# A change to a kernel

A Trainium2 kernel in Tile. Each change is traced through the code before it is run; then its result is given, and at the end why.

## The inputs

From the reference program:

~~~python
D_MODEL = 2048
BATCH = 1
SEQ = 256
DEPTH = 1
NUM_MIXERS = 2
N_GLA_LAYERS = (DEPTH + NUM_MIXERS - 1) // NUM_MIXERS
N_GDN_LAYERS = DEPTH // NUM_MIXERS
EPS = 1e-6
CHUNK = 64
PLE_DIM = 256
D_FF = ((8 * D_MODEL + 3 * 256 - 1) // (3 * 256)) * 256
GLA_HEADS = 4
GLA_DK = D_MODEL // (2 * GLA_HEADS)
GLA_DV = D_MODEL // GLA_HEADS
GLA_KEY_DIM = GLA_HEADS * GLA_DK
GLA_VAL_DIM = GLA_HEADS * GLA_DV
GLA_GATE_RANK = 16
GLA_GATE_NORM = 16.0
GLA_PROJ = 2 * GLA_KEY_DIM + 2 * GLA_VAL_DIM + 2 * GLA_GATE_RANK
GDN_QK_HEADS = D_MODEL // 128
GDN_V_HEADS = 2 * GDN_QK_HEADS
GDN_DK = 128
GDN_DV = 128
GDN_KEY_DIM = GDN_QK_HEADS * GDN_DK
GDN_VAL_DIM = GDN_V_HEADS * GDN_DV
GDN_CONV_DIM = 2 * GDN_KEY_DIM + GDN_VAL_DIM
CONV_W = 5
GDN_PROJ = GDN_CONV_DIM + GDN_VAL_DIM + 4 * GDN_V_HEADS
HEAD_DIM = 64
A_HEADS = 8
A_WIDTH = A_HEADS * HEAD_DIM
CHUNK_2 = 128
B_WIDTH = 768
CONV_WIDTH = 3
DILATION_PATTERNS = ((128, 1), (512, 4), (2048, 16))
D_FF_2 = 4 * D_MODEL
def setup_inputs(seed=0):
    out = dict(first_inputs(seed))
    for name, value in second_inputs(seed + 1).items():
        if name != "x":
            out[name + "_2"] = value
    return out
def setup_inputs(seed=0):
    import zlib
    import numpy as np
    out = dict(_drawn_inputs(seed))
    spreads = {}
    factors = {'ple_norm': 5.79,
     'attn_norm_2': 2.733,
     'q_norm_2': 44.828,
     'k_norm_2': 42.734,
     'mlp_norm_2': 11.393,
     'sgu_b_2': 4.743}
    for name, (base, spread) in spreads.items():
        noise = np.random.default_rng([zlib.crc32(name.encode()), seed]).standard_normal(out[name].shape)
        drawn = base * np.exp(spread * noise) if base else spread * noise
        out[name] = __import__('jax').numpy.asarray(drawn.astype(out[name].dtype))
    for name, factor in factors.items():
        out[name] = (out[name] * factor).astype(out[name].dtype)
    return out
~~~

## The kernel

This version passes the check below.

~~~python
from collections import deque
from contextlib import ExitStack
import concourse.bass as bass
import concourse.tile as tile
from concourse import mybir
from concourse._compat import with_exitstack
from concourse.masks import make_identity
F32 = mybir.dt.float32
F32R = mybir.dt.float32r
BF16 = mybir.dt.bfloat16
I32 = mybir.dt.int32
U8 = mybir.dt.uint8
AF = mybir.ActivationFunctionType
ALU = mybir.AluOpType
AX = mybir.AxisListType
PSUM = bass.MemoryType.PSUM
P = 128
T = 256
D = 2048
DFF = 5632
DFF2 = 8192
EPS = 1e-6
NEG = -1.0e30
LOOKAHEAD = 4
RAW_BUFS = 6
WAIT = 1
class Act:
    def __init__(self, nkt):
        self.nkt = nkt
        self.tiles = {}
        self.ready = [False] * nkt
@with_exitstack
def block_kernel(
    ctx: ExitStack,
    tc: tile.TileContext,
    x, p, mixer_norm, gla_w_in, gla_w_gate_up, gla_b_gate, gla_out_norm, gla_w_out,
    ffn_norm, ffn_w_in, ffn_w_out, ple_norm, ple_w_gate, ple_w_proj, final_norm,
    attn_norm_2, w_in_2, sgu_w_2, sgu_b_2, conv_w_2, q_norm_2, k_norm_2, w_out_2,
    mlp_norm_2, w_mlp_in_2, w_mlp_out_2, out,
):
    nc = tc.nc
    x, p, out = x[0], p[0, 0], out[0]
    gla_w_in, gla_w_out = gla_w_in[0], gla_w_out[0]
    ffn_w_in, ffn_w_out = ffn_w_in[0], ffn_w_out[0]
    ple_w_gate, ple_w_proj = ple_w_gate[0], ple_w_proj[0]
    w_in_2, w_out_2 = w_in_2[0], w_out_2[0]
    w_mlp_in_2, w_mlp_out_2 = w_mlp_in_2[0], w_mlp_out_2[0]
    const = ctx.enter_context(tc.tile_pool(name="const", bufs=1))
    small = ctx.enter_context(tc.tile_pool(name="small", bufs=20))
    slots = ctx.enter_context(tc.tile_pool(name="slots", bufs=31))
    rawp = ctx.enter_context(tc.tile_pool(name="rawp", bufs=RAW_BUFS))
    whp = ctx.enter_context(tc.tile_pool(name="whp", bufs=LOOKAHEAD + 1))
    wlp = ctx.enter_context(tc.tile_pool(name="wlp", bufs=LOOKAHEAD + 1))
    accp = ctx.enter_context(tc.tile_pool(name="accp", bufs=4, space=PSUM))
    auxp = ctx.enter_context(tc.tile_pool(name="auxp", bufs=4, space=PSUM))
    act = nc.scalar.activation
    vtt = nc.vector.tensor_tensor
    vts = nc.vector.tensor_scalar
    stt = nc.vector.scalar_tensor_tensor
    def slot(name, shape=(P, 1024), dtype=F32):
        return slots.tile(list(shape), dtype, tag="s", name=name)
    def aux(name="aux"):
        return auxp.tile([P, 512], F32, tag="aux", name=name)
    def sm(n, name="smt"):
        return small.tile([P, 64], F32, tag="sm", name=name)[:, 0:n]
    def a_tile(a, kt, part):
        key = (kt // 4, part)
        if key not in a.tiles:
            a.tiles[key] = slot(f"xt{'hl'[part]}", dtype=F32R)
        return a.tiles[key]
    def a_ap(a, kt, n, part):
        o = (kt % 4) * T
        return a_tile(a, kt, part)[:, o:o + n * T]
    def a_lhs(a, kt, tt, part):
        o = (kt % 4) * T + tt * P
        return a.tiles[kt // 4, part][:, o:o + P]
    def split_to(a, kt, n, src, gain=None):
        hi, lo = a_ap(a, kt, n, 0), a_ap(a, kt, n, 1)
        if gain is None:
            act(hi, src, AF.Copy)
            vtt(lo, src, hi.bitcast(F32), op=ALU.subtract)
        else:
            act(hi, src, AF.Copy, scale=gain)
            stt(lo, src, gain, hi.bitcast(F32), op0=ALU.mult, op1=ALU.subtract)
        for k in range(kt, kt + n):
            a.ready[k] = True
    def transposes(kt, n, src):
        pt = aux("trp")
        for i in range(n):
            for tt in range(2):
                o = i * T + tt * P
                nc.tensor.transpose(pt[:, o:o + P], src(kt + i, tt), ident)
        return pt
    def split_pair(a, kt, n, pt, gains=None):
        if gains is None:
            split_to(a, kt, n, pt[:, 0:n * T])
        else:
            for i in range(n):
                split_to(a, kt + i, 1, pt[:, i * T:(i + 1) * T], gains[kt + i])
    def transpose_pair(a, kt, n, src, gains=None):
        split_pair(a, kt, n, transposes(kt, n, src), gains)
    chunks = []
    state = {"load": 0, "split": 0, "tick": 0, "credit": 0}
    deferred = deque()
    bg = ([], [])
    def defer(delay, fn):
        deferred.append((state["tick"] + delay, fn))
    def step_bg():
        done = False
        for lane in bg:
            for g in list(lane):
                try:
                    if next(g) != WAIT:
                        done = True
                        break
                except StopIteration:
                    lane.remove(g)
                    done = True
                    break
        return done
    def run_deferred(force=False):
        done = False
        while deferred and (force or deferred[0][0] <= state["tick"]):
            _, fn = deferred.popleft()
            fn()
            done = True
            if force:
                break
        return done
    def need(cond):
        while not cond():
            if not run_deferred(True) and not step_bg():
                raise AssertionError("nothing left that would make the data")
    def tick(n):
        state["tick"] += 1
        run_deferred()
        state["credit"] += n
        if state["credit"] >= 512:
            state["credit"] = 0
            step_bg()
    units = []
    def unit(segs, kts, a, evac, pre=None):
        n = sum(s[2] for s in segs)
        u = {"n": n, "a": a, "evac": evac, "chunks": [], "pre": pre}
        for i in range(0, len(kts), 2):
            c = {"segs": segs, "n": n, "kts": kts[i:i + 2]}
            u["chunks"].append(len(chunks))
            chunks.append(c)
        units.append(u)
    def emit_load(i):
        c = chunks[i]
        n = c["n"]
        raw = rawp.tile([P, 2, 512], F32, tag="raw", name="raw")
        o = 0
        r0 = c["kts"][0][1]
        for w, c0, wd in c["segs"]:
            nc.sync.dma_start(
                out=raw[:, :, o:o + wd],
                in_=w[r0:r0 + 2 * P, c0:c0 + wd].rearrange("(a q) n -> q a n", q=P),
            )
            o += wd
        c["raw"] = raw
    def emit_split(i):
        c = chunks[i]
        n = c["n"]
        raw = c.pop("raw")
        hi = whp.tile([P, 2, 512], F32R, tag="wh", name="wh")
        lo = wlp.tile([P, 2, 512], F32R, tag="wl", name="wl")
        act(hi[:, :, 0:n], raw[:, :, 0:n], AF.Copy)
        vtt(lo[:, :, 0:n], raw[:, :, 0:n], hi[:, :, 0:n].bitcast(F32), op=ALU.subtract)
        c["hi"], c["lo"] = hi, lo
    def advance(i):
        while state["split"] < min(i + 1, len(chunks)):
            while state["load"] < min(state["split"] + RAW_BUFS, len(chunks)):
                if state["load"] in before_load:
                    load_x_block(before_load[state["load"]])
                emit_load(state["load"])
                state["load"] += 1
            emit_split(state["split"])
            state["split"] += 1
    def run_unit(u):
        n, a = u["n"], u["a"]
        if u["pre"] is not None:
            u["pre"]()
        acc = [accp.tile([P, 512], F32, tag="acc", name="acc") for _ in range(2)]
        nch = len(u["chunks"])
        for ci, i in enumerate(u["chunks"]):
            c = chunks[i]
            for kt, _ in c["kts"]:
                need(lambda: a.ready[kt])
            advance(i + min(LOOKAHEAD, 1 + i // 2))
            hi, lo = c.pop("hi"), c.pop("lo")
            nk = len(c["kts"])
            order = [(j, tt) for j in range(nk) for tt in range(2)]
            if i == len(chunks) - 1:
                order = [(j, tt) for tt in range(2) for j in range(nk)]
            for j, tt in order:
                    kt = c["kts"][j][0]
                    first = ci == 0 and j == 0
                    last = ci == nch - 1 and j == nk - 1
                    o = acc[tt][:, 0:n]
                    nc.tensor.matmul(o, lhsT=a_lhs(a, kt, tt, 0), rhs=hi[:, j, 0:n],
                                     start=first, stop=False)
                    nc.tensor.matmul(o, lhsT=a_lhs(a, kt, tt, 0), rhs=lo[:, j, 0:n],
                                     start=False, stop=False)
                    nc.tensor.matmul(o, lhsT=a_lhs(a, kt, tt, 1), rhs=hi[:, j, 0:n],
                                     start=False, stop=last)
            if ci < nch - 1:
                tick(n)
        u["evac"]([t[:, 0:n] for t in acc])
        tick(n)
    def rsqrt_mean(ss, n, inv):
        m, s, y, t, r = (sm(n, nm) for nm in ("rm", "rs", "ry", "rt", "rr"))
        vts(m, ss, inv, EPS, op0=ALU.mult, op1=ALU.add)
        act(s, m, AF.Sqrt)
        nc.vector.reciprocal(y, s)
        vtt(t, y, y, op=ALU.mult)
        vtt(t, t, m, op=ALU.mult)
        vts(t, t, -0.5, 1.5, op0=ALU.mult, op1=ALU.add)
        vtt(r, y, t, op=ALU.mult)
        return r
    def sumsq(src, ss_col):
        act(junk[:, 0:src.shape[-1]], src, AF.Square, accum_out=ss_col)
    def token_scale(ss, nb):
        s = sm(2, "ssum")
        nc.vector.tensor_reduce(
            s, ss.rearrange("q (t b) -> q t b", b=nb), axis=AX.X, op=ALU.add)
        return rsqrt_mean(s, 2, 1.0 / D)
    hs = {}
    def h_ap(tt, c, w=512):
        return hs[tt, c // 2][:, (c % 2) * 512:(c % 2) * 512 + w]
    def h_src(kt, tt):
        return hs[tt, kt // 8][:, (kt % 8) * P:(kt % 8 + 1) * P]
    def defer_block(a, c, src, gains, late=0):
        defer(2 + late, lambda: transpose_pair(a, 4 * c, 2, src, gains))
        defer(3 + late, lambda: transpose_pair(a, 4 * c + 2, 2, src, gains))
    ctx.enter_context(tc.manual_schedule())
    ident = const.tile([P, P], F32, name="ident")
    junk2 = const.tile([P, 512], F32, name="junk2")
    junk = const.tile([P, 512], F32, name="junk")
    vec = const.tile([P, P], F32, name="vec")
    mixg = const.tile([P, 16], F32, name="mixg")
    nc.vector.memset(junk[:, 0:1], 1.0)
    act(junk[:, 1:2], junk[:, 0:1], AF.Sqrt)
    make_identity(nc, ident)
    mrow = slot("mrow")
    nc.scalar.dma_start(out=mrow[0:16, 0:P], in_=mixer_norm[0].rearrange("(a q) -> a q", q=P))
    xs = {}
    for tt in range(2):
        for hf in range(2):
            xs[tt, hf] = slot("xs")
    def load_x_block(c):
        for tt in range(2):
            nc.sync.dma_start(
                out=xs[tt, c // 2][:, (c % 2) * 512:(c % 2 + 1) * 512],
                in_=x[tt * P:(tt + 1) * P, c * 512:(c + 1) * 512])
    load_x_block(0)
    before_load = {1: 1, 2: 2, 4: 3}
    wg = [slot("wg") for _ in range(2)]
    wgr = [slot("wgr", dtype=F32R) for _ in range(2)]
    vrow = slot("vrow")
    r = 0
    for z in range(2):
        nc.gpsimd.memset(wg[z][0:96, :], 0.0)
        for i in range(3):
            b = i * 32 + z * 16
            nc.gpsimd.dma_start(out=wg[z][b:b + 16, :], in_=gla_w_gate_up[0, z])
    for v in (ffn_norm, ple_norm, attn_norm_2, mlp_norm_2):
        nc.gpsimd.dma_start(out=vrow[r:r + 16, 0:P], in_=v[0].rearrange("(a q) -> a q", q=P))
        r += 16
    nc.gpsimd.dma_start(out=vrow[64:80, 0:P], in_=gla_b_gate[0].rearrange("z (a q) -> (z a) q", q=P))
    nc.gpsimd.dma_start(out=vrow[80:84, 0:P], in_=gla_out_norm[0].rearrange("(a q) -> a q", q=P))
    nc.gpsimd.dma_start(out=vrow[84:92, 0:P], in_=sgu_b_2[0])
    for i in range(2):
        nc.gpsimd.dma_start(out=vrow[92:93, i * 64:(i + 1) * 64], in_=q_norm_2)
        nc.gpsimd.dma_start(out=vrow[93:94, i * 64:(i + 1) * 64], in_=k_norm_2)
    nc.gpsimd.dma_start(out=vrow[94:112, 0:P], in_=conv_w_2[0].rearrange("i (a q) -> (i a) q", q=P))
    G_FFN = [vec[:, k:k + 1] for k in range(0, 16)]
    G_PLE = [vec[:, k:k + 1] for k in range(16, 32)]
    G_ATT = [vec[:, k:k + 1] for k in range(32, 48)]
    G_MLP = [vec[:, k:k + 1] for k in range(48, 64)]
    B_GATE = [vec[:, k:k + 1] for k in range(64, 80)]
    G_OUT = [vec[:, 80 + k % 4:81 + k % 4] for k in range(16)]
    SGU_B = vec[:, 84:92]
    GQ, GK = vec[:, 92:93], vec[:, 93:94]
    CONV = [[vec[:, 94 + i * 6 + k:95 + i * 6 + k] for k in range(6)] for i in range(3)]
    gqk = const.tile([P, 1], F32, name="gqk")
    def transpose_consts():
        pt = aux("vt")
        nc.tensor.transpose(pt[:, 0:112], vrow[0:112, 0:P], ident[0:112, 0:112])
        nc.vector.tensor_copy(vec[:, 0:112], pt[:, 0:112])
        vts(gqk, GQ, GK, 0.125, op0=ALU.mult, op1=ALU.mult)
    x_a = Act(16)
    o_a = Act(16)
    f_a = Act(16)
    G_MIX = [mixg[:, k:k + 1] for k in range(16)]
    pt = aux("mt")
    nc.tensor.transpose(pt[:, 0:16], mrow[0:16, 0:P], ident[0:16, 0:16])
    nc.vector.tensor_copy(mixg, pt[:, 0:16])
    def x_src(kt, tt):
        return xs[tt, kt // 8][:, (kt % 8) * P:(kt % 8 + 1) * P]
    ss_x = sm(8, "ssx")
    def x_steps():
        def squares(c):
            for tt in range(2):
                src = xs[tt, c // 2][:, (c % 2) * 512:(c % 2 + 1) * 512]
                col = ss_x[:, tt * 4 + c:tt * 4 + c + 1]
                if tt == 0:
                    sumsq(src, col)
                else:
                    stt(junk2, src, 1.0, src, op0=ALU.mult, op1=ALU.mult, accum_out=col)
        pts = [transposes(2 * k, 2, x_src) for k in range(2)]
        split_pair(x_a, 0, 1, pts[0], G_MIX)
        advance(0)
        split_to(x_a, 1, 1, pts[0][:, T:2 * T], G_MIX[1])
        split_pair(x_a, 2, 2, pts[1], G_MIX)
        yield
        for k in range(2, 8):
            transpose_pair(x_a, 2 * k, 2, x_src, G_MIX)
            if k % 2:
                squares(k // 2 - 1)
            yield
        squares(3)
        st["r_x"] = token_scale(ss_x, 4)
        xs.clear()
        transpose_consts()
        yield
    st = {}
    qT = [slot("qT") for _ in range(2)]
    kT = [slot("kT") for _ in range(2)]
    TF, TP = {}, {}
    have = set()
    stgs = {}
    lrs = const.tile([P, 192], F32R, name="lrs")
    lrT = const.tile([96, T], F32R, name="lrT")
    def evac_qk(parts):
        def f(acc):
            need(lambda: "r_x" in st)
            r_x = st["r_x"]
            stg = slot("stg")
            n = sum(w for _, _, w in parts)
            for tt in range(2):
                act(stg[:, tt * 512:tt * 512 + n], acc[tt], AF.Copy, scale=r_x[:, tt:tt + 1])
            if parts[0][0] == "lr":
                for tt in range(2):
                    b = tt * 96
                    raw = stg[:, tt * 512:tt * 512 + 32]
                    for c in (0, 64):
                        nc.vector.tensor_copy(lrs[:, b + c:b + c + 32], raw)
                    vtt(lrs[:, b + 32:b + 64], raw, lrs[:, b:b + 32].bitcast(F32), op=ALU.subtract)
            def tr(kind, f0, o):
                def g():
                    if kind == "lr":
                        ptl = aux("lrt")
                        for tt in range(2):
                            nc.tensor.transpose(ptl[0:96, tt * P:(tt + 1) * P],
                                                lrs[:, tt * 96:(tt + 1) * 96].bitcast(F32), ident)
                        nc.scalar.copy(lrT, ptl[0:96, 0:T])
                        st["lrT"] = lrT
                    else:
                        ptq = aux("qkt")
                        for i in range(2):
                            for tt in range(2):
                                b = tt * 512 + o + i * P
                                nc.tensor.transpose(ptq[:, i * T + tt * P:i * T + (tt + 1) * P],
                                                    stg[:, b:b + P], ident)
                        dst = (qT if kind == "q" else kT)[f0 // 512]
                        d0 = (f0 % 512) // P * T
                        if kind == "q":
                            act(dst[:, d0:d0 + 512], ptq, AF.Copy, scale=0.0625)
                        else:
                            nc.vector.tensor_copy(dst[:, d0:d0 + 512], ptq)
                    have.add((kind, f0))
                return g
            o = 0
            for j, (kind, f0, w) in enumerate(parts):
                if kind != "lr":
                    stgs[kind, f0] = (stg, o)
                defer((5 if parts[0] == ("k", 0, 256) else 3) + j, tr(kind, f0, o))
                o += w
        return f
    vs = {}
    def evac_v(c):
        def f(acc):
            for tt in range(2):
                if (tt, c // 2) not in vs:
                    vs[tt, c // 2] = [slot("v", dtype=F32R) for _ in range(2)]
                vh, vl = (t[:, (c % 2) * 512:(c % 2 + 1) * 512] for t in vs[tt, c // 2])
                sc = st["r_x"][:, tt:tt + 1]
                act(vh, acc[tt], AF.Copy, scale=sc)
                stt(vl, acc[tt], sc, vh.bitcast(F32), op0=ALU.mult, op1=ALU.subtract)
            have.add(("v", c))
        return f
    sil = {}
    def evac_og(c):
        def f(acc):
            s = slot("sil")
            for tt in range(2):
                act(s[:, tt * 512:(tt + 1) * 512], acc[tt], AF.Silu, scale=st["r_x"][:, tt:tt + 1])
            sil[c] = s
        return f
    def gla_gate(hp):
        while "lrT" not in st or "wgr" not in st:
            yield WAIT
        while hp == 1 and ("begun", 0) not in st:
            yield WAIT
        ab = []
        for z in range(2):
            g = slot("TF")
            TF[z, hp] = g
            a = slot("ab")
            ab.append(a)
            for hf in range(2):
                pg = aux("gk")
                for i in range(2):
                    dl = hp * 4 + hf * 2 + i
                    nc.tensor.matmul(pg[:, i * T:(i + 1) * T], lhsT=wgr[z][0:96, dl * P:(dl + 1) * P],
                                     rhs=st["lrT"], start=True, stop=True)
                for i in range(2):
                    o = (hf * 2 + i) * T
                    b = B_GATE[z * 8 + hp * 4 + hf * 2 + i]
                    act(a[:, o:o + T], pg[:, i * T:(i + 1) * T], AF.Abs, bias=b)
                    vts(g[:, o:o + T], pg[:, i * T:(i + 1) * T], b, 0.0, op0=ALU.add, op1=ALU.min)
                yield
        for a in ab:
            act(a, a, AF.Exp, scale=-1.0)
            yield
            if hp:
                yield
        for a in ab:
            act(a, a, AF.Ln, bias=1.0)
            yield
            if hp:
                yield
        for z in range(2):
            vtt(TF[z, hp], TF[z, hp], ab[z], op=ALU.subtract)
            yield
            if hp:
                yield
        for z in range(2):
            act(TF[z, hp], TF[z, hp], AF.Exp, scale=0.0625)
            yield
            if hp:
                yield
        st["decay", hp] = True
    TP_OFF = {2: 0, 4: 512, 8: 768, 16: 896, 32: 960, 64: 992}
    def totals(z, hp, h):
        if h == 1:
            t = TF[z, hp]
        else:
            t = TP[z, hp][:, TP_OFF[h]:TP_OFF[h] + 1024 // h]
        return t.rearrange("q (a b) -> q a b", b=2)
    A_t = {}
    def gla_scores(h, qq, kk):
        ptp = aux("gp")
        for hd in range(2):
            for jt in range(2):
                it = 1 - jt if h == 128 else jt
                for d in range(2):
                    b = (hd * 2 + d) * T
                    nc.tensor.matmul(ptp[:, (hd * 2 + jt) * P:(hd * 2 + jt + 1) * P],
                                     lhsT=kk[:, b + jt * P:b + (jt + 1) * P],
                                     rhs=qq[:, b + it * P:b + (it + 1) * P],
                                     start=(d == 0), stop=(d == 1))
        return ptp
    def gla_levels(hp):
        while not all((kd, f0) in have for kd in "qk" for f0 in (hp * 512, hp * 512 + 256)):
            yield WAIT
        while ("decay", hp) not in st:
            yield WAIT
        A = slot("A")
        A_t[hp] = A
        q, k = qT[hp], kT[hp]
        diag = sm(4, "diag")
        for hd in range(2):
            f0 = hp * 512 + hd * 256
            (tq, oq), (tk, ok) = stgs.pop(("q", f0)), stgs.pop(("k", f0))
            for tt in range(2):
                b = tt * 512
                i = hd * 2 + tt
                stt(junk2[:, 0:256], tq[:, b + oq:b + oq + 256], 0.125,
                    tk[:, b + ok:b + ok + 256], op0=ALU.mult, op1=ALU.mult,
                    accum_out=diag[:, i:i + 1])
            yield
        qf = slot("qf")
        vtt(qf, q, TF[0, hp], op=ALU.mult)
        for z in range(2):
            TP[z, hp] = slot("TP")
        yield
        for i in range(4):
            vts(A[:, i * P:(i + 1) * P], ident, diag[:, i:i + 1], None, op0=ALU.mult)
        kf = slot("kf")
        nc.scalar.copy(kf, k)
        qb, kb = q, k
        vtt(qb, q, TF[1, hp], op=ALU.mult)
        yield
        prev = None
        st["begun", hp] = True
        def merge(h, pp):
            if h == 128:
                act(A[:, 512:1024], pp, AF.Copy)
            else:
                lv = h.bit_length() - 1
                nc.vector.copy_predicated(A[:, 0:512], gmask[:, lv * 512:(lv + 1) * 512], pp)
        for h in (1, 2, 4, 8, 16, 32, 64, 128):
            sh = [P, 1024 // (2 * h), h]
            def half(tl, s):
                return tl.rearrange("q (a b h) -> q a b h", b=2, h=h)[:, :, s, :]
            def decay(tl, s, z):
                v = half(tl, s)
                vtt(v, v, totals(z, hp, h)[:, :, 1 - s:2 - s].to_broadcast(sh), op=ALU.mult)
            qm = slot("qm")
            nc.scalar.copy(half(qm, 1), half(qf, 1))
            nc.scalar.copy(half(qm, 0), half(qb, 0))
            if h < 64:
                for z in range(2):
                    t = totals(z, hp, h)
                    n = 1024 // (2 * h)
                    vtt(TP[z, hp][:, TP_OFF[2 * h]:TP_OFF[2 * h] + n], t[:, :, 0], t[:, :, 1],
                        op=ALU.mult)
            yield
            if h == 1:
                km = k
            else:
                km = slot("km")
                nc.scalar.copy(half(km, 0), half(kf, 0))
                nc.scalar.copy(half(km, 1), half(kb, 1))
            if h < 128:
                decay(qf, 1, 0)
                decay(qb, 0, 1)
            if prev is not None:
                merge(*prev)
            yield
            prev = (h, gla_scores(h, qm, km))
            if h == 1:
                yield
            if h < 128:
                decay(kf, 0, 0)
                decay(kb, 1, 1)
            if h < 16:
                yield
        yield
        merge(*prev)
        for z in range(2):
            del TF[z, hp], TP[z, hp]
        st["lv", hp] = True
        yield
    os_ = {}
    r_os = {}
    def gla_av(hp):
        while ("lv", hp) not in st:
            yield WAIT
        A = A_t.pop(hp)
        Ah, Al = (slot("Ar", dtype=F32R) for _ in range(2))
        act(Ah, A, AF.Copy)
        vtt(Al, A, Ah.bitcast(F32), op=ALU.subtract)
        yield
        os_[hp] = [slot("o") for _ in range(2)]
        sso = sm(4, "sso")
        for hd in range(2):
            while ("v", hp * 2 + hd) not in have:
                yield WAIT
            for it in range(2):
                po = aux("po")
                for jt in range(2):
                    o = (0 if jt == it else 512) + (hd * 2 + jt) * P
                    for n, (aa, vp) in enumerate(((Ah, 0), (Ah, 1), (Al, 0))):
                        nc.tensor.matmul(po, lhsT=aa[:, o:o + P],
                                         rhs=vs[jt, hp][vp][:, hd * 512:(hd + 1) * 512],
                                         start=(jt == 0 and n == 0), stop=(jt == 1 and n == 2))
                yield
                i = it * 2 + hd
                nc.vector.tensor_copy(os_[hp][it][:, hd * 512:(hd + 1) * 512], po)
                sumsq(po, sso[:, i:i + 1])
        yield
        for tt in range(2):
            del vs[tt, hp]
        r_os[hp] = rsqrt_mean(sso, 4, 1.0 / 512)
        yield
    def gla_out(hp):
        for hd in range(2):
            c = hp * 2 + hd
            while c not in sil or hp not in r_os:
                yield WAIT
            s = sil.pop(c)
            for it in range(2):
                o = os_[hp][it][:, hd * 512:(hd + 1) * 512]
                i = it * 2 + hd
                stt(o, o, r_os[hp][:, i:i + 1], s[:, it * 512:(it + 1) * 512],
                    op0=ALU.mult, op1=ALU.mult)
            yield
            def src(kt, tt):
                b = (kt % 8) * P
                return os_[hp][tt][:, b:b + P]
            transpose_pair(o_a, 4 * c, 2, src, G_OUT)
            yield
            transpose_pair(o_a, 4 * c + 2, 2, src, G_OUT)
            yield
    KT = lambda kts, r0=0: [(k, r0 + k * P) for k in kts]
    K16 = KT(range(16))
    QC, KC, VC, OC, LC = 0, 1024, 2048, 4096, 6144
    W = gla_w_in
    unit([(W, KC, 512)], K16, x_a, evac_qk([("k", 0, 256), ("k", 256, 256)]))
    unit([(W, LC, 32), (W, QC, 256)], K16, x_a, evac_qk([("lr", 0, 32), ("q", 0, 256)]))
    unit([(W, QC + 256, 512)], K16, x_a, evac_qk([("q", 256, 256), ("q", 512, 256)]))
    unit([(W, QC + 768, 256), (W, KC + 512, 256)], K16, x_a,
         evac_qk([("q", 768, 256), ("k", 512, 256)]))
    unit([(W, KC + 768, 256)], K16, x_a, evac_qk([("k", 768, 256)]))
    for c in range(4):
        unit([(W, VC + c * 512, 512)], K16, x_a, evac_v(c))
    for c in range(4):
        unit([(W, OC + c * 512, 512)], K16, x_a, evac_og(c))
    def load_x():
        for tt in range(2):
            for hf in range(2):
                hs[tt, hf] = slot("h")
                nc.gpsimd.dma_start(out=hs[tt, hf], in_=x[tt * P:(tt + 1) * P, hf * 1024:(hf + 1) * 1024])
    def evac_res(a, gains, key, first=None, last=True):
        def make(c):
            def f(acc):
                if c == 0 and last:
                    st[key] = sm(8, key)
                for tt in range(2):
                    vtt(h_ap(tt, c), h_ap(tt, c), acc[tt], op=ALU.add)
                if last:
                    for tt in range(2):
                        sumsq(h_ap(tt, c), st[key][:, tt * 4 + c:tt * 4 + c + 1])
                    defer_block(a, c, h_src, gains)
                    if c == 3:
                        st["r_" + key] = token_scale(st[key], 4)
            return f
        return make
    ev = evac_res(f_a, G_FFN, "ssf")
    for c in range(4):
        unit([(gla_w_out, c * 512, 512)], K16, o_a, ev(c), pre=load_x if c == 0 else None)
    def hidden_src(tl):
        def src(kt, tt):
            b = tt * 512 + (kt % 4) * P
            return tl[:, b:b + P]
        return src
    def ffn_blocks(a, b0, nb):
        for b in range(nb):
            box = {}
            def ev_gate(acc, box=box):
                s = slot("sg")
                for tt in range(2):
                    act(s[:, tt * 512:(tt + 1) * 512], acc[tt], AF.Silu,
                        scale=st["r_ssf"][:, tt:tt + 1])
                box["s"] = s
            def ev_up(acc, box=box, b=b):
                s = box["s"]
                for tt in range(2):
                    o = s[:, tt * 512:(tt + 1) * 512]
                    stt(o, acc[tt], st["r_ssf"][:, tt:tt + 1], o, op0=ALU.mult, op1=ALU.mult)
                defer_block(a, b, hidden_src(s), None)
            col = (b0 + b) * 512
            unit([(ffn_w_in, col, 512)], K16, f_a, ev_gate)
            unit([(ffn_w_in, DFF + col, 512)], K16, f_a, ev_up)
    p_a = Act(16)
    ps_ = {}
    for half, (b0, nb) in enumerate(((0, 6), (6, 5))):
        ha = Act(nb * 4)
        ffn_blocks(ha, b0, nb)
        ev = evac_res(p_a, G_PLE, "ssp", last=half == 1)
        for c in range(4):
            unit([(ffn_w_out, c * 512, 512)], KT(range(nb * 4), b0 * 512), ha, ev(c))
    e_a = Act(2)
    def load_p():
        t = slot("p")
        nc.gpsimd.dma_start(out=t.rearrange("q (t n) -> q t n", t=2)[:, :, 0:T],
                            in_=p.rearrange("(t q) n -> q t n", q=P))
        fnb = [slot("fnb") for _ in range(2)]
        for i in range(2):
            nc.gpsimd.dma_start(out=fnb[i],
                                in_=final_norm[i * 1024:(i + 1) * 1024].partition_broadcast(P))
        st["fnb"] = fnb
        defer(4, lambda: transpose_pair(e_a, 0, 2, lambda kt, tt: t[:, tt * 512 + kt * P:tt * 512 + (kt + 1) * P]))
    units[-1]["pre"] = load_p
    q_a = Act(16)
    def ev_proj(c):
        def f(acc):
            t = slot("pp")
            for tt in range(2):
                act(t[:, tt * 512:(tt + 1) * 512], acc[tt], AF.Copy)
            st["pp", c] = t
        return f
    def ev_ple(c):
        def f(acc):
            if c == 0:
                st["s1"], st["s2"] = sm(8, "s1"), sm(8, "s2")
            t = st.pop(("pp", c))
            sg = slot("sgm")
            fb = st["fnb"][c // 2][:, (c % 2) * 512:(c % 2 + 1) * 512]
            for tt in range(2):
                o = sg[:, tt * 512:(tt + 1) * 512]
                act(o, acc[tt], AF.Sigmoid, scale=st["r_ssp"][:, tt:tt + 1])
            for tt in range(2):
                o = sg[:, tt * 512:(tt + 1) * 512]
                h = h_ap(tt, c)
                vtt(o, o, t[:, tt * 512:(tt + 1) * 512], op=ALU.mult)
                vtt(h, h, o, op=ALU.add)
                sumsq(h, st["s1"][:, tt * 4 + c:tt * 4 + c + 1])
            for tt in range(2):
                h = h_ap(tt, c)
                vtt(h, h, fb, op=ALU.mult)
                sumsq(h, st["s2"][:, tt * 4 + c:tt * 4 + c + 1])
            defer_block(q_a, c, h_src, G_ATT, 3)
            if c == 3:
                r1 = token_scale(st["s1"], 4)
                s2 = sm(2, "ssum")
                nc.vector.tensor_reduce(
                    s2, st["s2"].rearrange("q (t b) -> q t b", b=4), axis=AX.X, op=ALU.add)
                vtt(s2, s2, r1, op=ALU.mult)
                vtt(s2, s2, r1, op=ALU.mult)
                r2 = rsqrt_mean(s2, 2, 1.0 / D)
                rr = sm(2, "rr2")
                vtt(rr, r1, r2, op=ALU.mult)
                st["r1"], st["rr2"] = r1, rr
        return f
    for c in range(4):
        unit([(ple_w_proj, c * 512, 512)], KT(range(2)), e_a, ev_proj(c))
        unit([(ple_w_gate, c * 512, 512)], K16, p_a, ev_ple(c))
    n_block1 = len(units)
    y_a = Act(16)
    reg = {}
    def reg_ap(kind, tt, o, w):
        if kind == "av":
            if "av" not in st:
                st["av"] = slot("av")
            return st["av"][:, tt * 512 + o:tt * 512 + o + w]
        if (kind, tt) not in reg:
            reg[kind, tt] = slot(kind)
        return reg[kind, tt][:, o:o + w]
    REGIONS = [("u", 0, 512), ("av", 512, 1024), ("bb", 1024, 1792), ("bc", 1792, 2560),
               ("bx", 2560, 3328), ("q", 3328, 4096), ("k", 4096, 4864), ("vv", 4864, 5632)]
    def ev_in2(c0, n, then=None):
        def f(acc):
            rr = st["rr2"]
            for tt in range(2):
                sc = rr[:, tt:tt + 1]
                for kind, a, b in REGIONS:
                    lo, hi = max(a, c0), min(b, c0 + n)
                    if lo >= hi:
                        continue
                    src = acc[tt][:, lo - c0:hi - c0]
                    if kind == "bx":
                        z = reg_ap("bc", tt, lo - a, hi - lo)
                        stt(z, src, sc, z, op0=ALU.mult, op1=ALU.mult)
                    elif kind == "u":
                        m = st["mix"][tt]
                        stt(m, src, sc, m, op0=ALU.mult, op1=ALU.mult)
                    else:
                        act(reg_ap(kind, tt, lo - a, hi - lo), src, AF.Copy, scale=sc)
            have.add(("in2", c0))
            if then is not None:
                then()
        return f
    amask = {}
    def make_masks():
        dif = slot("dif", dtype=I32)
        tmp = slot("tmpi", dtype=I32)
        am = slot("amask", shape=(P, 2048), dtype=BF16)
        nc.gpsimd.iota(dif[:, 0:P], pattern=[[-1, P]], base=0, channel_multiplier=1)
        nc.gpsimd.iota(dif[:, P:384], pattern=[[-1, T]], base=P, channel_multiplier=1)
        yield
        for pi, step in ((1, 4), (2, 16)):
            m = am[:, pi * 384:(pi + 1) * 384]
            vts(tmp[:, 0:384], dif[:, 0:384], step - 1, None, op0=ALU.bitwise_and)
            vts(m, tmp[:, 0:384], 0, NEG, op0=ALU.not_equal, op1=ALU.mult)
        nc.vector.memset(am[:, 0:384], 0.0)
        yield
        for pi in range(3):
            m = am[:, pi * 384:(pi + 1) * 384]
            nc.gpsimd.affine_select(out=m[:, 0:P], in_=m[:, 0:P], compare_op=ALU.is_ge, fill=NEG,
                                    base=0, pattern=[[-1, P]], channel_multiplier=1)
            nc.gpsimd.affine_select(out=m[:, P:384], in_=m[:, P:384], compare_op=ALU.is_ge, fill=NEG,
                                    base=P, pattern=[[-1, T]], channel_multiplier=1)
        nc.gpsimd.affine_select(out=am[:, P:384], in_=am[:, P:384], compare_op=ALU.is_ge, fill=NEG,
                                base=0, pattern=[[1, T]], channel_multiplier=-1)
        amask["m"] = am
        yield
    def attention():
        rn = {}
        for kd in "qk":
            ssh = sm(24, "ssh")
            for tt in range(2):
                sq = slot("sq")
                src = reg[kd, tt][:, 0:768]
                act(sq[:, 0:768], src, AF.Square)
                yield
                nc.vector.tensor_reduce(ssh[:, tt * 12:(tt + 1) * 12],
                                        sq[:, 0:768].rearrange("q (h d) -> q h d", d=64),
                                        axis=AX.X, op=ALU.add)
            yield
            rn[kd] = rsqrt_mean(ssh, 24, 1.0 / 64)
            yield
        tq = {kd: [slot(kd + "h"), slot(kd + "h")] for kd in "qk"}
        for kd in "qk":
            for tt in range(2):
                s3 = reg[kd, tt][:, 0:768].rearrange("q (h d) -> q h d", d=64)
                vtt(s3, s3, rn[kd][:, tt * 12:(tt + 1) * 12].unsqueeze(2).to_broadcast([P, 12, 64]),
                    op=ALU.mult)
                yield
        for pr in range(3):
            for kd in "qk":
                pt = aux("qkh")
                for i in range(2):
                    for tt in range(2):
                        f0 = (pr * 2 + i) * P
                        nc.tensor.transpose(pt[:, i * T + tt * P:i * T + (tt + 1) * P],
                                            reg[kd, tt][:, f0:f0 + P], ident)
                dst = tq[kd][pr // 2][:, (pr % 2) * 512:(pr % 2 + 1) * 512]
                if kd == "q":
                    act(dst, pt, AF.Copy, scale=gqk)
                else:
                    nc.vector.tensor_copy(dst, pt)
            yield
        for kd in "qk":
            for tt in range(2):
                del reg[kd, tt]
        negm, den = sm(24, "negm"), sm(24, "den")
        yt = [slot("y0"), slot("y1")]
        pipe = {}
        while ("in2", 4864) not in have or ("in2", 5376) not in have:
            yield WAIT
        def s_scores(h):
            b, o = (h % 2) * 64, (h // 2) % 4 * T
            q, k = (tq[kd][h // 8][b:b + 64, o:o + T] for kd in "qk")
            pt = aux("sc")
            nc.tensor.matmul(pt[:, 0:P], lhsT=q[:, 0:P], rhs=k[:, 0:P], start=True, stop=True)
            nc.tensor.matmul(pt[:, P:384], lhsT=q[:, P:T], rhs=k, start=True, stop=True)
            pipe["sc", h] = pt
        def s_mask(h):
            pi = h // 4
            e = slot("e")[:, 0:384]
            vtt(e, pipe.pop(("sc", h))[:, 0:384], amask["m"][:, pi * 384:(pi + 1) * 384], op=ALU.add)
            nc.vector.tensor_reduce(negm[:, h:h + 1], e[:, 0:P], axis=AX.X, op=ALU.max, negate=True)
            nc.vector.tensor_reduce(negm[:, 12 + h:13 + h], e[:, P:384], axis=AX.X, op=ALU.max,
                                    negate=True)
            pipe["e", h] = e
        def s_exp(h):
            e = pipe["e", h]
            act(e[:, 0:P], e[:, 0:P], AF.Exp, bias=negm[:, h:h + 1], accum_out=den[:, h:h + 1])
            act(e[:, P:384], e[:, P:384], AF.Exp, bias=negm[:, 12 + h:13 + h],
                accum_out=den[:, 12 + h:13 + h])
        def s_tr(h):
            e = pipe.pop(("e", h))
            pt = aux("eT")
            for i in range(3):
                nc.tensor.transpose(pt[:, i * P:(i + 1) * P], e[:, i * P:(i + 1) * P], ident)
            eT = slot("eTs")[:, 0:384]
            nc.scalar.copy(eT, pt[:, 0:384])
            pipe["eT", h] = eT
        def s_av(h):
            eT = pipe.pop(("eT", h))
            po = aux("oh")
            v = [reg["vv", tt][:, h * 64:(h + 1) * 64] for tt in range(2)]
            nc.tensor.matmul(po[:, 0:64], lhsT=eT[:, 0:P], rhs=v[0], start=True, stop=True)
            nc.tensor.matmul(po[:, 64:P], lhsT=eT[:, P:T], rhs=v[0], start=True, stop=False)
            nc.tensor.matmul(po[:, 64:P], lhsT=eT[:, T:384], rhs=v[1], start=False, stop=True)
            n = 8 if h < 8 else 4
            dst = yt[h // 8][:, 0:2 * n * 64].rearrange("q (t h d) -> q t h d", t=2, d=64)
            nc.vector.tensor_copy(dst[:, :, h % 8, :], po[:, 0:P].rearrange("q (t d) -> q t d", t=2))
        stages = [s_scores, s_mask, s_exp, s_tr, s_av]
        for s in range(12 + len(stages) - 1):
            for j in reversed(range(len(stages))):
                if 0 <= s - j < 12:
                    stages[j](s - j)
            yield
        lse, mx, al, sa, wt = sm(24, "lse"), sm(8, "mx"), sm(24, "al"), sm(8, "sa"), sm(24, "wt")
        act(lse, den, AF.Ln)
        vtt(lse, lse, negm, op=ALU.subtract)
        v4 = lambda t: t.rearrange("q (t g s) -> q t g s", t=2, g=3)
        w4 = lambda t: t.rearrange("q (t s) -> q t s", t=2)
        vtt(w4(mx), v4(lse)[:, :, 0, :], v4(lse)[:, :, 1, :], op=ALU.max)
        vtt(w4(mx), w4(mx), v4(lse)[:, :, 2, :], op=ALU.max)
        for g in range(3):
            vtt(v4(al)[:, :, g, :], v4(lse)[:, :, g, :], w4(mx), op=ALU.subtract)
        act(al, al, AF.Exp)
        yield
        vtt(w4(sa), v4(al)[:, :, 0, :], v4(al)[:, :, 1, :], op=ALU.add)
        vtt(w4(sa), w4(sa), v4(al)[:, :, 2, :], op=ALU.add)
        for g in range(3):
            vtt(v4(wt)[:, :, g, :], v4(den)[:, :, g, :], w4(sa), op=ALU.mult)
        nc.vector.reciprocal(wt, wt)
        vtt(wt, wt, al, op=ALU.mult)
        yield
        for i, n in ((0, 8), (1, 4)):
            t = yt[i][:, 0:2 * n * 64].rearrange("q (t h d) -> q t h d", t=2, d=64)
            w = wt.rearrange("q (t h) -> q t h", t=2)[:, :, i * 8:i * 8 + n]
            vtt(t, t, w.unsqueeze(3).to_broadcast([P, 2, n, 64]), op=ALU.mult)
            yield
        def y_src(kt, tt):
            pr = kt - 10
            n = 8 if pr < 4 else 4
            b = tt * n * 64 + (pr % 4) * P
            return yt[pr // 4][:, b:b + P]
        for kt in (10, 12, 14):
            transpose_pair(y_a, kt, 2, y_src)
            yield
    def conv():
        zt = slot("zt")
        nc.vector.memset(zt[:, 0:4], 0.0)
        nc.vector.memset(zt[:, 260:264], 0.0)
        tmp = slot("ctmp")
        for k in range(6):
            pt = aux("cv")
            for i, kind in enumerate(("bc", "bb")):
                for tt in range(2):
                    nc.tensor.transpose(pt[:, i * T + tt * P:i * T + (tt + 1) * P],
                                        reg[kind, tt][:, k * P:(k + 1) * P], ident)
            z = zt[:, (k % 2) * 260:(k % 2) * 260 + 260]
            t = tmp[:, (k % 2) * 512:(k % 2) * 512 + T]
            act(z[:, 4:260], pt[:, 0:T], AF.Copy)
            act(t, pt[:, 0:T], AF.Copy, scale=CONV[2][k])
            yield
            stt(t, z[:, 3:259], CONV[1][k], t, op0=ALU.mult, op1=ALU.add)
            stt(t, z[:, 2:258], CONV[0][k], t, op0=ALU.mult, op1=ALU.add)
            vtt(t, t, pt[:, T:512], op=ALU.mult)
            yield
            split_to(y_a, 4 + k, 1, t)
        yield
        for kind in ("bc", "bb"):
            for tt in range(2):
                del reg[kind, tt]
    def sgu_weights():
        w = slot("sguw")
        nc.gpsimd.dma_start(out=w.rearrange("q (h j) -> q h j", h=8),
                            in_=sgu_w_2[0].rearrange("h i j -> i h j"))
        for _ in range(2):
            yield
        nc.gpsimd.affine_select(out=w, in_=w, compare_op=ALU.is_ge, fill=0.0, base=0,
                                pattern=[[0, 8], [-1, P]], channel_multiplier=1)
        for _ in range(3):
            yield
        wt = slot("sguT")
        for b in range(2):
            pt = aux("sgt")
            for i in range(4):
                h = b * 4 + i
                nc.tensor.transpose(pt[:, i * P:(i + 1) * P], w[:, h * P:(h + 1) * P], ident)
            nc.scalar.copy(wt[:, b * 512:(b + 1) * 512], pt)
            yield
        st["sguT"] = wt
    def sgu():
        mt = slot("mix")
        mix = [mt[:, tt * 512:(tt + 1) * 512] for tt in range(2)]
        for b in range(2):
            pt = aux("sgm")
            for i in range(4):
                h = b * 4 + i
                rhs = st["av"].rearrange("q (t n) -> q t n", t=2)[:, :, h * 64:(h + 1) * 64]
                nc.tensor.matmul(pt[:, i * P:(i + 1) * P], lhsT=st["sguT"][:, h * P:(h + 1) * P],
                                 rhs=rhs, start=True, stop=True)
            yield
            for tt in range(2):
                src = pt.rearrange("q (h t d) -> q t h d", t=2, d=64)[:, tt]
                dst = mix[tt][:, b * 256:(b + 1) * 256].rearrange("q (h d) -> q h d", d=64)
                vtt(dst, src, SGU_B[:, b * 4:b * 4 + 4].unsqueeze(2).to_broadcast([P, 4, 64]),
                    op=ALU.add)
            yield
        st["mix"] = mix
        del st["sguT"]
    def y_done():
        mix = st["mix"]
        def src(kt, tt):
            return mix[tt][:, kt * P:(kt + 1) * P]
        defer_block(y_a, 0, src, None)
    def in2(c0, n, then=None, pre=None):
        unit([(w_in_2, c0, n)], K16, q_a, ev_in2(c0, n, then), pre)
    for i in range(3):
        in2(3328 + i * 512, 512, (lambda: bg[0].append(attention())) if i == 2 else None)
    in2(4864, 512)
    in2(5376, 256)
    for i in range(4):
        in2(1024 + i * 512, 512)
    in2(3072, 256, lambda: bg[1].append(conv()))
    in2(512, 512, lambda: bg[1].append(sgu()))
    last_u = {}
    def ev_u(acc):
        need(lambda: "mix" in st)
        ev_in2(0, 512, y_done)(acc)
    unit([(w_in_2, 0, 512)], K16, q_a, ev_u)
    m_a = Act(16)
    def ev_out2(c):
        def f(acc):
            if c == 0:
                st["ssm"] = sm(8, "ssm")
            for tt in range(2):
                h = h_ap(tt, c)
                stt(h, h, st["r1"][:, tt:tt + 1], acc[tt], op0=ALU.mult, op1=ALU.add)
            for tt in range(2):
                sumsq(h_ap(tt, c), st["ssm"][:, tt * 4 + c:tt * 4 + c + 1])
            defer_block(m_a, c, h_src, G_MLP)
            if c == 3:
                st["r_m"] = token_scale(st["ssm"], 4)
        return f
    for c in range(4):
        unit([(w_out_2, c * 512, 512)], KT([10, 11, 12, 13, 14, 15, 4, 5, 6, 7, 8, 9, 0, 1, 2, 3]),
             y_a, ev_out2(c))
    def mlp_blocks(a, b0, nb):
        for b in range(nb):
            def ev_h(acc, b=b):
                s = slot("rl")
                for tt in range(2):
                    act(s[:, tt * 512:(tt + 1) * 512], acc[tt], AF.Relu,
                        scale=st["r_m"][:, tt:tt + 1])
                for tt in range(2):
                    o = s[:, tt * 512:(tt + 1) * 512]
                    vtt(o, o, o, op=ALU.mult)
                defer_block(a, b, hidden_src(s), None)
            unit([(w_mlp_in_2, (b0 + b) * 512, 512)], K16, m_a, ev_h)
    def ev_final(c, last):
        def f(acc):
            for tt in range(2):
                h = h_ap(tt, c)
                for o in (0, 256) if last and c == 3 and tt == 1 else (0,):
                    w = 256 if last and c == 3 and tt == 1 else 512
                    vtt(h[:, o:o + w], h[:, o:o + w], acc[tt][:, o:o + w], op=ALU.add)
                    if last:
                        q = nc.scalar if o else nc.sync
                        q.dma_start(out=out[tt * P:(tt + 1) * P, c * 512 + o:c * 512 + o + w],
                                    in_=h[:, o:o + w])
        return f
    for half in range(2):
        ha = Act(32)
        mlp_blocks(ha, half * 8, 8)
        for c in range(4):
            unit([(w_mlp_out_2, c * 512, 512)], KT(range(32), half * 4096), ha,
                 ev_final(c, half == 1))
    gm_t = slot("gmask", shape=(P, 4096), dtype=U8)
    gmask = gm_t
    ji, ii = slot("ji", dtype=I32), slot("ii", dtype=I32)
    nc.gpsimd.iota(ji[:, 0:P], pattern=[[0, P]], base=0, channel_multiplier=1)
    nc.gpsimd.iota(ii[:, 0:P], pattern=[[1, P]], base=0, channel_multiplier=0)
    def level_masks():
        while "r_x" not in st:
            yield WAIT
        for z in range(2):
            for _ in range(2):
                yield
            act(wgr[z][0:96, :], wg[z][0:96, :], AF.Copy)
            yield
        while "lrT" not in st:
            yield WAIT
        for z in range(2):
            vtt(wgr[z][64:96, :], wg[z][64:96, :], wgr[z][64:96, :].bitcast(F32), op=ALU.subtract)
            yield
        st["wgr"] = True
        vtt(ji[:, 0:P], ji[:, 0:P], ii[:, 0:P], op=ALU.bitwise_xor)
        for lv in range(7):
            for r4 in range(4):
                o = lv * 512 + r4 * P
                vts(gm_t[:, o:o + P], ji[:, 0:P], 1 << lv, None, op0=ALU.is_ge)
            if lv % 2:
                yield
    for job in (x_steps(), gla_gate(0), gla_levels(0), gla_levels(1)):
        bg[0].append(job)
    for job in (level_masks(), gla_gate(1), gla_av(0), gla_av(1), gla_out(0), gla_out(1)):
        bg[1].append(job)
    for i, u in enumerate(units):
        if i == n_block1 - 4:
            bg[0].append(make_masks())
            bg[1].append(sgu_weights())
        run_unit(u)
_INS = ["x", "p", "mixer_norm", "gla_w_in", "gla_w_gate_up", "gla_b_gate", "gla_out_norm",
        "gla_w_out", "ffn_norm", "ffn_w_in", "ffn_w_out", "ple_norm", "ple_w_gate", "ple_w_proj",
        "final_norm", "attn_norm_2", "w_in_2", "sgu_w_2", "sgu_b_2", "conv_w_2", "q_norm_2",
        "k_norm_2", "w_out_2", "mlp_norm_2", "w_mlp_in_2", "w_mlp_out_2"]
_OUTS = [((1, 256, 2048), "float32")]
def kernel(**inputs):
    import numpy as _np
    import concourse.bacc as _bacc
    import concourse.tile as _tile
    from concourse import mybir as _mybir
    from concourse.bass_utils import run_bass_kernel_spmd as _run
    nc = _bacc.Bacc("TRN2", target_bir_lowering=False, num_devices=1)
    arrays, args = {}, []
    for name in _INS:
        a = _np.ascontiguousarray(inputs[name])
        arrays[f"in_{name}_dram"] = a
        args.append(nc.dram_tensor(f"in_{name}_dram", a.shape, _mybir.dt.from_np(a.dtype), kind="ExternalInput").ap())
    for i, (shape, dtype) in enumerate(_OUTS):
        dt = _mybir.dt.from_np(_np.dtype(dtype))
        args.append(nc.dram_tensor(f"out_{i}_dram", shape, dt, kind="ExternalOutput").ap())
    with _tile.TileContext(nc) as tc:
        block_kernel(tc, *args)
    r = _run(nc, [arrays], core_ids=[0])
    got = tuple(r.results[0][f"out_{i}_dram"] for i in range(len(_OUTS)))
    return got[0]
~~~

## The check

Each version is built for the chip and then run in the instruction-level simulator with its race detector on. The run must end, and the outputs must be finite and agree with the reference within bounds. A version can fail by a data race, a semaphore race, a deadlock, NaN or inf, wrong values, a read of memory that it has not written, or a refusal by the build. The simulator fills memory that was never written with NaN and refuses most reads of bytes that still belong to an earlier tile. Tile gives a tile its slot at its first write; tiles of one tag take their slots in the order in which the code first writes them, while other ready work may be reordered; a deadlock over slots is found when the kernel is built.

## Change 1, to the kernel above

~~~diff
--- before.py
+++ after.py
@@ -47,7 +47,7 @@
     w_mlp_in_2, w_mlp_out_2 = w_mlp_in_2[0], w_mlp_out_2[0]
     const = ctx.enter_context(tc.tile_pool(name="const", bufs=1))
     small = ctx.enter_context(tc.tile_pool(name="small", bufs=20))
-    slots = ctx.enter_context(tc.tile_pool(name="slots", bufs=31))
+    slots = ctx.enter_context(tc.tile_pool(name="slots", bufs=29))
     rawp = ctx.enter_context(tc.tile_pool(name="rawp", bufs=RAW_BUFS))
     whp = ctx.enter_context(tc.tile_pool(name="whp", bufs=LOOKAHEAD + 1))
     wlp = ctx.enter_context(tc.tile_pool(name="wlp", bufs=LOOKAHEAD + 1))
~~~

### Trace

1. Single hunk: `slots` goes from `bufs=31` to `bufs=29`. Every `slot()` call uses tag `"s"`, 4096 bytes per partition, so only the number of live tiles of that tag changes. No PSUM bank, semaphore, shape or index moves.

2. Space: the pool shrinks by 2 × 4096 bytes, so the build gains room. Closed.

3. Question: does any first write find 29 tiles still holding later accesses? `tc.manual_schedule()` suggests code order is kept, so the count follows the emission. `tick` runs deferred work, then `step_bg` once per 512 credits, one non-WAIT step per lane.

4. Unit 0 (n=512, 8 chunks). `need` forces the first `x_steps` step; ticks 1-6 run k=2..7, tick 7 sets `r_x` and clears `xs`. At most here: x_a 8, xs 4, wg 2, vrow, mrow, ji, ii = 18. `level_masks` starts in lane 1 at tick 7. The evac writes stg1. This closes below 29.

5. Unit 1 (n=288) steps at ticks 10, 12, 14, 16. wgr[0] is written at 10, kT[0] at 12, wgr[1] at 16; stg2 comes from the evac. The `lr` transpose is deferred to tick 18, qT[0] to 19. In unit 2, `st["wgr"]` is set at tick 20 and gmask is begun. `gla_gate(0)` runs ticks 21-32 and its end at 34 sets decay; its two ab tiles are freed at 29 and 30. ji and ii are freed by 23.

6. Unit 2 writes stg3, which holds q256 and q512; unit 3 writes stg4 (q768, k512); unit 4 writes stg5 (k768). Unit 4 has n=256, so it steps at 34, 36, 38, 40. `gla_levels(0)` does diag at 36 and 38, freeing stg1 and stg2, then qf at 40. stg3, stg4 and stg5 stay: `stgs.pop` for hp=1 happens only in `gla_levels(1)`.

7. Unit 5 (v, c=0), ticks 41-47 before its evac:
- 41: A and kf written.
- 42: `begun` set, h=1 writes qm and both TP; lane 1 starts `gla_gate(1)` with TF, ab. Live: x_a 8, wgr 2, gmask 1, qT/kT 4, stg 3, TF(hp0) 2, A 1, qf/kf 2, qm 1, TP 2, TF(hp1) 1, ab 1 = 28.
- 43: wgr[0] has its last read. 44: scores free qm, second TF and ab arrive: 28.
- 45: the kf/kb decays free TF(hp0) and the gate frees wgr[1]: 25.
- 46: h=2 writes qm: 26. 47: km written: 27.

8. Then `evac_v(0)` runs before tick 48. For each tt it makes `vs[tt, c // 2] = [slot("v", dtype=F32R) for _ in range(2)]`, four tiles in all. 27 + 4 = 31, exactly the old count. With 29, tt=0 takes the last two slots and the `act(vh, ...)` of tt=1 needs a 30th.

9. Question: can a holder leave first? qm and km of h=2 end at `gla_scores` in tick 48. That is PE work after the evac in code order, but PE does not depend on ACT's stalled write. If PE were allowed ahead, two slots would return and tt=1 would fit, with 29 live. So this spot alone might be survived.

10. Next spot, tick 49: h=4 does `nc.scalar.copy(half(qm, 1), half(qf, 1))` into a new qm. Live: x_a 8, gmask 1, qT/kT 4, stg 3, A 1, qf/kf 2, TP 2, TF(hp1) 2, ab 2, v 4 = 29, so qm is the 30th and km at tick 50 the 31st.

11. Holders at that write: ab ends at the subtract after `act(a, a, AF.Ln, bias=1.0)`, emitted from tick 50 on, on the same ScalarE queue behind the waiting copy, and `tc.manual_schedule()` keeps code order on that queue. TF(hp1) is used by that subtract and later by `gla_levels(1)`. x_a is needed by the remaining v and og units, whose evacs use ScalarE too. stg3-5 and the hp1 q/k tiles wait for `gla_levels(1)`, behind `gla_levels(0)` in its lane. qf, kf, TP, A, gmask and hp0's q/k serve the levels themselves. v waits for `gla_av(0)`, which needs `("lv", 0)`. Nothing frees without that copy: a cycle.

12. Other tags (`sm`, `raw`, `wh`, `wl`, `acc`, `aux`) keep their counts; later phases need no count after this point.

13. Weighing: the demand reaches 31 at the first v evac, and even the lenient reading needs 30 at the next level. No data fault precedes it, since a tile without a slot is never written. The expected end is a slot deadlock, found at build.

Verdict before the run: it deadlocks (chance of passing: 4 in 100).

### Result

The version deadlocked.

~~~text
DeadlockException: Deadlock detected!
Tile qm_1444 (needed by I-1445, InstTensorCopy from kernel.py::513) is waiting for a slot of tag 's' of pool 'slots' (bufs=29); all of that tag's slots are held by A_1098, TF_1239, TF_1302, TP_1181, TP_1182, ab_1240, ab_1303, gmask_136, kT_132, kT_133, kf_1207, qT_130, qT_131, qf_1179, stg_1008, stg_1176, stg_833, v_1404, v_1405, v_1408, v_1409, xth_153, xth_208, xth_274, xth_341, xtl_154, xtl_209, xtl_275, xtl_342.
Tile raw_1474 (needed by I-1475, InstDMACopy from kernel.py::157) is waiting for a slot of tag 'raw' (without tag= or offset=, a tile's tag is its name) of pool 'rawp' (bufs=6); all of that tag's slots are held by raw_1311, raw_1338, raw_1362, raw_1386, raw_1426, raw_1449.
If the tiles on a line above must be live at the same time, raise bufs= for their tag or give some of them another tag.
  line 1086, in kernel: with _tile.TileContext(nc) as tc:
~~~

## Trying a fix

Steps 8 and 10 found it: qm_1444, the h=4 copy at tick 49, is the 30th tile. Among the 29 holders, stg_833, stg_1008 and stg_1176 wait only for the hp=1 diagonals. Reading them early returns three slots before the v tiles come.

~~~diff
--- before.py
+++ after.py
@@ -452,4 +452,17 @@
         return t.rearrange("q (a b) -> q a b", b=2)
     A_t = {}
+    diags = {}
+    def diagonal(hp, hd):
+        if hd == 0:
+            diags[hp] = sm(4, "diag")
+        diag = diags[hp]
+        f0 = hp * 512 + hd * 256
+        (tq, oq), (tk, ok) = stgs.pop(("q", f0)), stgs.pop(("k", f0))
+        for tt in range(2):
+            b = tt * 512
+            i = hd * 2 + tt
+            stt(junk2[:, 0:256], tq[:, b + oq:b + oq + 256], 0.125,
+                tk[:, b + ok:b + ok + 256], op0=ALU.mult, op1=ALU.mult,
+                accum_out=diag[:, i:i + 1])
     def gla_scores(h, qq, kk):
         ptp = aux("gp")
@@ -472,15 +485,9 @@
         A_t[hp] = A
         q, k = qT[hp], kT[hp]
-        diag = sm(4, "diag")
         for hd in range(2):
-            f0 = hp * 512 + hd * 256
-            (tq, oq), (tk, ok) = stgs.pop(("q", f0)), stgs.pop(("k", f0))
-            for tt in range(2):
-                b = tt * 512
-                i = hd * 2 + tt
-                stt(junk2[:, 0:256], tq[:, b + oq:b + oq + 256], 0.125,
-                    tk[:, b + ok:b + ok + 256], op0=ALU.mult, op1=ALU.mult,
-                    accum_out=diag[:, i:i + 1])
-            yield
+            if hp == 0:
+                diagonal(0, hd)
+            yield
+        diag = diags[hp]
         qf = slot("qf")
         vtt(qf, q, TF[0, hp], op=ALU.mult)
@@ -494,4 +501,7 @@
         qb, kb = q, k
         vtt(qb, q, TF[1, hp], op=ALU.mult)
+        if hp == 0:
+            for hd in range(2):
+                diagonal(1, hd)
         yield
         prev = None
~~~

The stg tiles end by tick 42, after the deferred k768 transpose, so both peaks of 31 become 28. The step count of gla_levels stays, and all hp=1 stagings exist at tick 41. One small diag tile lives longer, well within 20. The tightest later place is the MLP: m_a 8, h 4, ha 16 and one rl make exactly 29. A miscount there, or one more held tile, is the main risk. Chance of passing: 88 in 100.

The patched version passed the check.

The run confirms that the build completes with 29 slots and that the outputs agree. It measures no slot count, and the patched version was not run on a chip. The patch cures the fault: three holders end early and `bufs=29` stays whole. It gives up the later placement of four VectorE products, now ahead of the h=1 level. "both peaks of 31" leaves out a third, the h=8 km, by the same count. The MLP's counted 29 leaves no spare.

## Why change 1 failed

The deciding rule, from the message, is that a tile waits until a slot of its tag is free. It becomes a deadlock when every holder's last use depends on the waiting write, here through the in-order ScalarE queue and the lane order of the levels. With `bufs=31` the same lines were protected by the two further slots, which let qm and then km in.

On a chip. The build stops while the instructions are being ordered, so no program exists and nothing reaches a chip.

The trace in hindsight. Steps 10 and 11 hold: step 10's tally matches the message's holder list, and step 11's account of why nothing frees agrees with it. Step 9 left open whether the tt=1 v tiles could still get slots at the first v evacuation; the message settles it, since all four hold slots and the blocked write is the later qm. Step 3's premise that code order is kept under `tc.manual_schedule()` was an inference, and the result fits it only within each engine's queue: by the trace's count the tt=1 v tiles could get slots only because the h=2 score matmuls, emitted after them, went ahead. Step 12 left the later phases uncounted, which was enough for a build that stops earlier; the patched version, which passed, had to fit them in 29 as well.

To carry over. When the `bufs` of a tag shared by many tiles is lowered, count the tiles with later uses at each first write in emission order, and where the count exceeds `bufs`, check whether every holder's last use depends on that write, through data, through the tag's order of first writes or, under `tc.manual_schedule()`, behind it in its engine's code order.
